# A change to a kernel

A Trainium2 kernel in raw Bass. Each change is traced through the code before it is run; then its result is given, and at the end why.

## The inputs

From the reference program:

~~~python
D_MODEL = 1024
BATCH = 1
SEQ = 1024
DEPTH = 1
DEC_BATCH = 8
DEC_SEQ = 1
PAST_LEN = 4096
PAGE_SIZE = 128
D_MIX = D_MODEL
NSA_WIDTH = D_MIX // 2
SSM_WIDTH = D_MIX - NSA_WIDTH
HEAD_DIM = 64
N_HEADS = NSA_WIDTH // HEAD_DIM
N_KV = 2
GQA = N_HEADS // N_KV
KV_WIDTH = N_KV * HEAD_DIM
N_BRANCH = 3
CMP_BLOCK = 32
SEL_BLOCK = 64
CMP_PER_SEL = SEL_BLOCK // CMP_BLOCK
N_SEL = 16
WINDOW = 512
WIN_QBLOCK = 128
SEL_QCHUNK = 32
SSM_GROUP = 16
N_SSM_GROUPS = SSM_WIDTH // SSM_GROUP
SSM_STATE = 64
N_BUCKETS = 32
MAX_DISTANCE = 128
N_MEM = 256
MEM_HEADS = 4
MEM_HEAD_DIM = 128
MEM_WIDTH = MEM_HEADS * MEM_HEAD_DIM
D_FF = -(-(8 * D_MODEL) // (3 * 256)) * 256
EPS = 1e-6
NEG = -1e30
TINY = 1e-30
FORCE = 1e4
SCALE = HEAD_DIM ** -0.5
MEM_SCALE = MEM_HEAD_DIM ** -0.5
OFF_KVC = NSA_WIDTH
OFF_KVS = OFF_KVC + 2 * KV_WIDTH
OFF_KVW = OFF_KVS + 2 * KV_WIDTH
OFF_GATE = OFF_KVW + 2 * KV_WIDTH
OFF_U = OFF_GATE + N_HEADS * N_BRANCH
IN_COLS = OFF_U + SSM_WIDTH
~~~

The reference program's inputs, by name, type and shape:

~~~text
x_prompt: float32 [1, 1024, 1024]
x_sample: float32 [8, 1, 1024]
cache_kv_cmp: float32 [1, 320, 128, 2, 2, 64]
cache_kv_sel: float32 [1, 320, 128, 2, 2, 64]
cache_kv_win: float32 [1, 8, 512, 2, 2, 64]
state_ssm_re: float32 [1, 8, 32, 64]
state_ssm_im: float32 [1, 8, 32, 64]
cache_mem_kv: float32 [1, 8, 256, 2, 4, 128]
page_table: int32 [8, 32]
mem_prompt: float32 [1, 256, 1024]
w_in: float32 [1, 1024, 1816]
w_out: float32 [1, 1024, 1024]
norm_g: float32 [1, 6, 1024]
grp_norm_g: float32 [1, 1024]
cmp_pos: float32 [1, 2, 32, 64]
cmp_proj: float32 [1, 2, 64, 64]
rel_bias: float32 [32, 8]
ssm_a_re: float32 [1, 32, 64]
ssm_a_im: float32 [1, 32, 64]
ssm_b_re: float32 [1, 32, 64, 16]
ssm_b_im: float32 [1, 32, 64, 16]
ssm_c_re: float32 [1, 32, 16, 64]
ssm_c_im: float32 [1, 32, 16, 64]
ssm_d: float32 [1, 512]
ssm_log_dt: float32 [1, 32]
glu_w: float32 [1, 512, 512]
glu_b: float32 [1, 512]
mem_norm_g: float32 [1, 1024]
xq: float32 [1, 1024, 512]
xkv: float32 [1, 1024, 1024]
xo: float32 [1, 512, 1024]
ffn_wi: float32 [1, 1024, 5632]
ffn_wo: float32 [1, 2816, 1024]
~~~

## The kernel

This version passes the check below. Parts that the changes do not touch are left out, as marked.

~~~python
from contextlib import ExitStack
from math import log, pi
import numpy as np
import concourse.bass as bass
from concourse import mybir
F32 = mybir.dt.float32
F32R = mybir.dt.float32r
I32 = mybir.dt.int32
U32 = mybir.dt.uint32
ALU = mybir.AluOpType
ACT = mybir.ActivationFunctionType
X = mybir.AxisListType.X
P = 128
D = 1024
KD = D // P
T = 1024
NT = T // P
DB = 8
TC = T + DB
CH = TC // 3
HD = 64
NH = 8
NKV = 2
GQ = NH // NKV
KVC = 3 * 2 * NKV * HD
NG = 3 * NH
OFF_U = NH * HD + KVC + NG
CB = 32
WIN = 512
PAST = 4096
PAGE = 128
NPAGE = PAST // PAGE
NSB = PAST // 64
PICK = 13
SLOTS = PICK + 2
PARAM_DMAS = 9
ROWS = 8
LINES = 64 // ROWS
SL = SLOTS * LINES
SK = SL + 1
GAT0 = [11, 11, 10]
NPAIR = 16
L4 = 4
NC = T // L4
NF = 22
DFF = NF * P
FG = 3
NGRP = -(-NF // FG)
FFN_ITEMS = 2 * NF + 4 * NGRP
XH = 4
NM = 256
EPS = 1e-6
TINY = 1e-30
SC = HD ** -0.5
NEG = -1e30 / SC
FLOOR = -1e20 / SC
XSC = P ** -0.5
QS = 4
AHEAD = 2
NPM = AHEAD + 1
VL = T + P - 1
def bucket_ranges():
    n = np.arange(T)
    big = 16 + (np.log(np.maximum(n, 16).astype(np.float32) / 16) / log(8) * 16).astype(np.int32)
    b = np.where(n < 16, n, np.minimum(big, 31))
    return [(int(v), int(np.argmax(b == v)), int(T - 1 - np.argmax(b[::-1] == v))) for v in np.unique(b)]
def token_tile(i):
    return (i * P, P) if i < NT else (T, DB)
def attention_units():
    out = []
    for i in range(NT):
        out.append((i, 0, 0, 0, 4 * (i + 1)))
        for h in range(NH):
            out.append((i, h, 1, 0, P * (i + 1)))
            k0 = max(0, i - 4) * P
            out.append((i, h, 2, k0, P * (i + 1) - k0))
    return out
SUMS_AT = 2
BETWEEN = {SUMS_AT + 3 * 4 * DB + 1 + 2 * b: [("sT", b), ("sP", b)] for b in range(DB)}
BETWEEN.update({122: ["sc"], 124: ["sps", "scT"], 127: ["sov", "ix1"], 130: ["ix2"]})
def ffn_items():
    items = []
    for grp in range(NGRP):
        for k in group_tiles(grp):
            items += [("g", k), ("u", k)]
        items += [("o", grp, m) for m in range(0, 8, 2)]
    return items
def group_tiles(grp):
    return range(grp * FG, min(NF, (grp + 1) * FG))
GLU_AFTER = {4: 2, 9: 3}
def unit_number(i, h, br):
    return i * (2 * NH + 1) + (2 * h + br if br else 0)
def residual_plan(n):
    order = []
    for i in range(NT + 3):
        if i <= NT:
            order.append((f"b{n}", i))
        if i >= 2:
            order.append((f"f{n}", i - 2))
    return order
def psum_plan():
# ... lines 102 to 114 left out
    for a in range(n + AHEAD + 1):
        if a < n:
            order.append(("SC", a))
        if AHEAD <= a < n + AHEAD:
            order.append(("TR", a - AHEAD))
        if a > AHEAD:
            order.append(("PV", a - AHEAD - 1))
        order += BETWEEN.get(a, [])
    order += [("glu", m, c) for m in range(2) for c in range(2)]
# ... lines 124 to 149 left out
def hymba_step(nc, x_prompt, x_sample, cache_kv_cmp, cache_kv_sel, cache_kv_win, state_ssm_re, state_ssm_im,
# ... lines 151 to 155 left out
    U = psum_plan()
    AT = attention_units()
    ctx = ExitStack()
    with ctx:
        def sb(name, shape, dt=F32):
            return ctx.enter_context(nc.sbuf_tensor(name, shape, dt))
        def sem(name):
            return ctx.enter_context(nc.semaphore(name))
# ... lines 164 to 195 left out
        A = sb("A", [P, 49504])
        def at(first, *shape):
            n = int(np.prod(shape))
            v = A[:, first:first + n]
            if len(shape) == 2:
                v = v.rearrange("p (a b) -> p a b", b=shape[1])
            elif len(shape) == 3:
                v = v.rearrange("p (a b c) -> p a b c", b=shape[1], c=shape[2])
            elif len(shape) == 4:
                v = v.rearrange("p (a b c d) -> p a b c d", b=shape[1], c=shape[2], d=shape[3])
            return v
        def exact(name, first, *shape, dt=F32R):
            v = nc.alloc_sbuf_tensor_at(name, [P, int(np.prod(shape))], dt, offset=arena_at + 4 * first)[:, :]
            if len(shape) == 2:
                v = v.rearrange("p (a b) -> p a b", b=shape[1])
            return v
        qT = at(0, 4, TC)
        vkeep = at(4128, NT, 2 * P)
        kTd = exact("kTd", 6176, 2 * NKV, T, dt=F32)
        kH = exact("kH", 33056, 2 * NKV, T)
        kL = exact("kL", 6176, 2 * NKV, T)
        qS = exact("qS", 43296, QS, P)
# ... lines 218 to 224 left out
        NS = 4
# ... lines 226 to 236 left out
        H = at(18464, NC + 1, 2, NPAIR)
        CP = at(37152, 2, NPAIR, 5, 32)
# ... lines 239 to 242 left out
        WT = at(44896, 2, NPAIR, P)
# ... lines 244 to 260 left out
        SQ = at(37152, 4, TC)
        RS = at(41280, TC)
# ... lines 263 to 267 left out
        BT = at(18464, NH, T)
        far = at(37152, NH, P)
        Pm = at(38176, NPM, T)
        PT = at(41248, 2, T)
# ... lines 272 to 331 left out
        PS = ctx.enter_context(nc.psum_tensor("PS", [P, 8, 512], F32))
        def slot(key):
            s = U[key] % 4
            return PS[:, 2 * s:2 * s + 2, :].rearrange("p a b -> p (a b)")
        def chunked(key):
            s = U[key] % 4
            return PS[:, 2 * s:2 * s + 2, 0:CH]
        bias_dram = nc.dram_tensor("bias_by_distance", [NH, VL], F32, kind="Internal").ap()
        win_row = nc.dram_tensor("new_window_row", [DB, 256], F32, kind="Internal").ap()
        sel_row = nc.dram_tensor("new_selected_row", [DB, 256], F32, kind="Internal").ap()
        filled = sem("filled")
# ... lines 343 to 435 left out
        def full(eng, key):
            eng.wait_ge(filled, U[key] + 1)
        def read_out(eng, key):
            eng.wait_ge(emptied[U[key] % 4], U[key] // 4 + 1)
        def free(ins, key):
            ins.then_inc(emptied[U[key] % 4], 1)
        class Own:
            def __init__(self, eng, s):
                self.eng, self.sem, self.n = eng, s, 0
            def step(self, ins):
                ins.then_inc(self.sem, 1)
                self.n += 1
            def settle(self):
                self.eng.wait_ge(self.sem, self.n)
            def then(self, ins):
                self.step(ins)
                self.settle()
# ... lines 453 to 481 left out
        NWO = 8
        def parts_at(n):
            return (wHm[n % 2], wLm[n % 2]) if n < NWO else (wH[n % 2], wL[n % 2])
        def last_unit(item):
            return ("wf", item[1], item[2] + 1, 1) if item[0] == "o" else item + (1,)
        def group_size(item):
            return len(group_tiles(item[1])) * 2 * P if item[0] == "o" else KD * P
# ... lines 489 to 512 left out
        def _(pe):
            item = [0]
            def open_(key):
                if U[key] >= 4:
                    pe.wait_ge(emptied[U[key] % 4], U[key] // 4)
                return slot(key)
            def mm(out, lhsT, rhs, start=True, stop=True):
                return nc.tensor.matmul(out, lhsT=lhsT, rhs=rhs, start=start, stop=stop, skip_group_check=True)
            def tr(out, in_):
                b, n = in_.base_partition(), in_.shape[0]
                return nc.tensor.transpose(out, in_, ident[b:b + n, b:b + n])
            def next_weights():
                it = item[0]
                item[0] += 1
                pe.wait_ge(w_loaded[it % NS], 16 * (it // NS + 1))
                return wring[:, it % NS]
            def dense(stage, tiles, kts, rhs):
                for m in tiles:
                    a, b = (stage, m, 0), (stage, m, 1)
                    open_(a)
                    open_(b)
                    outs = [chunked(a)[:, 0], chunked(a)[:, 1], chunked(b)[:, 0]]
                    k, last = 0, sum(kts) - 1
                    for n, kt in enumerate(kts):
                        w = next_weights()
                        for kk in range(kt):
                            r = rhs(k)
                            for c in range(3):
                                ins = mm(outs[c], w[:, kk], r[:, c * CH:(c + 1) * CH], k == 0, k == last)
                                if k == last and c >= 1:
                                    ins.then_inc(filled, 1)
                            k += 1
            def exact_products(outs, wh, wl, xh, xl, first, last):
                for n, (w, x) in enumerate(((wl, xh), (wh, xl), (wh, xh))):
                    for c in range(3):
                        ins = mm(outs[c], w, x[:, c * CH:(c + 1) * CH], first and n == 0, last and n == 2)
                        if last and n == 2 and c >= 1:
                            ins.then_inc(filled, 1)
            pe.wait_ge(consts, 5)
            pe.wait_ge(params, 16 * PARAM_DMAS)
            s = open_("par")
            tr(s[:, 0:104], prow[0:104])
            tr(s[:, 104:120], dtrow[0:NPAIR])
            tr(s[:, 128:128 + NPAIR], drow[0:NPAIR]).then_inc(filled, 1)
            def norm_transposes(i):
                n = token_tile(i)[1]
                pe.wait_ge(xn_ready, i + 1)
                s = open_(("n1", i))
                for k in range(KD):
                    ins = tr(s[:, k * P:k * P + n], xin[0:n, i % 2, k * P:(k + 1) * P])
                ins.then_inc(filled, 1)
            def kv_transposes(i):
                pe.wait_ge(prod_ready, i + 1)
                s = open_(("kT", i))
                for br in range(2):
                    tr(s[:, br * P:(br + 1) * P], kvst[:, i % 2, 256 * (br + 1):256 * (br + 1) + P])
                for c in range(2):
                    ins = mm(s[:, 256 + 4 * c:260 + 4 * c], cprod[:, i % 2, c * P:(c + 1) * P], block_of[:, :])
                ins.then_inc(filled, 1)
            norm_transposes(0)
            norm_transposes(1)
            pe.wait_ge(wkv_in, 16)
            for i in range(NT + 1):
                c0, n = token_tile(i)
                read_out(pe, ("n1", i))
                s = open_(("kv", i))
                for k in range(KD):
                    mm(s[0:n, 0:512], hT[:, k, c0:c0 + n], wkv[:, k, 0:512], k == 0, k == KD - 1)
                    ins = mm(s[0:n, 512:KVC + NG], hT[:, k, c0:c0 + n], wkv[:, k, 512:KVC + NG], k == 0, k == KD - 1)
                ins.then_inc(filled, 1)
                if i + 2 <= NT:
                    norm_transposes(i + 2)
                if i:
                    kv_transposes(i - 1)
            read_out(pe, ("kT", NT - 1))
            s = open_("cproj")
            mm(s[:, 0:32], pblk[:, 0], csum[:, 0])
            mm(s[0:32, 32:32 + P], csum[:, 1], pblk[:, 1]).then_inc(filled, 1)
            pe.wait_ge(c_in, 64)
            s = open_("C")
            for n in range(8):
                ins = tr(s[0:HD, n * P:(n + 1) * P], craw[:, n])
            ins.then_inc(filled, 1)
            s = open_("h0")
            for part in range(2):
                for j in range(NPAIR):
                    c = (part * NPAIR + j) * DB
                    ins = tr(s[:, c:c + DB], h0row[0:DB, part, j * P:(j + 1) * P])
            ins.then_inc(filled, 1)
            dense("in", range(8), [KD], lambda k: hT[:, k])
            def s5_matrices(j):
                s = open_(("SA", j))
                for part in range(2):
                    tr(s[:, part * P:(part + 1) * P], WT[:, part, j])
                for l in range(L4):
                    for part in range(2):
                        ins = mm(s[32 * l:32 * l + 32, 512 + 32 * l:640], WT[:, part, j, 96:P],
                                 CP[:, part, j, 0:L4 - l].rearrange("p k c -> p (k c)"), part == 0, part == 1)
                ins.then_inc(filled, 1)
            pe.wait_ge(s5_built, 1)
            pe.wait_ge(u_moved, 1)
            s5_matrices(0)
            for j in range(NPAIR):
                if j + 1 < NPAIR:
                    s5_matrices(j + 1)
                read_out(pe, ("SA", j))
                s = open_(("SB", j))
                for part in range(2):
                    mm(s[:, part * NC:(part + 1) * NC], Wm[j % 2][:, part], U2[:, j])
                for part in range(2):
                    mm(s[:, 512 + part * DB:512 + (part + 1) * DB], Wm[j % 2][96:P, part], us3[96:P, j])
                mm(s[:, 528:528 + NC], Tm[j % 2], U2[:, j]).then_inc(filled, 1)
            for i in range(2):
                pe.wait_ge(mem_norm, i + 1)
                s = open_(("mn", i))
                for k in range(KD):
                    ins = tr(s[:, k * P:(k + 1) * P], mrow[:, i, k * P:(k + 1) * P])
                ins.then_inc(filled, 1)
            read_out(pe, ("mn", 0))
            read_out(pe, ("mn", 1))
            for c in range(8):
                w = next_weights()
                s = open_(("mk", c))
                for i in range(2):
                    for k in range(KD):
                        ins = mm(s[:, i * P:(i + 1) * P], memT[:, k, i * P:(i + 1) * P], w[:, k], k == 0, k == KD - 1)
                ins.then_inc(filled, 1)
            pe.wait_ge(s5_states, 1)
            for j in range(NPAIR):
                s = open_(("V", j))
                for part in range(2):
                    ins = mm(s[:, 0:NC], CP[:, part, j, 1:5].rearrange("p k c -> p (k c)"), H[:, 0:NC, part, j],
                             part == 0, part == 1)
                ins.then_inc(filled, 1)
            pe.wait_ge(hs_ready, 1)
            s = open_("ys")
            for j in range(NPAIR):
                q, m = j % 4, j // 4
                for part in range(2):
                    ins = mm(s[32 * q:32 * q + 32, m * DB:(m + 1) * DB], CP[:, part, j, 0], hs[:, part, j],
                             part == 0, part == 1)
            ins.then_inc(filled, 1)
            s = open_("st")
            tr(s[0:32, 0:P], H[:, NC].rearrange("p a j -> p (a j)")).then_inc(filled, 1)
            for q in range(4):
                s = open_(("sst", q))
                for n in range(8):
                    r = q * 8 + n
                    ins = tr(s[0:DB, n * P:(n + 1) * P], hs[:, r // NPAIR, r % NPAIR])
                ins.then_inc(filled, 1)
            for h in range(NH):
                pe.wait_ge(hank_in[h % 2], 16 * (h // 2 + 1))
                s = open_(("bt", h))
                for c in range(2):
                    ins = mm(s[:, c * 512:(c + 1) * 512], flip[:, :], hank[:, h % 2, c * 512:(c + 1) * 512])
                ins.then_inc(filled, 1)
            def compressed_branch(key):
                if key[0] == "sT":
                    b = key[1]
                    pe.wait_ge(summ_ready, b + 1)
                    s = open_(key)
                    for c in range(2):
                        ins = tr(s[:, c * P:(c + 1) * P], summ[:, b, c * P:(c + 1) * P])
                    ins.then_inc(filled, 1)
                elif key[0] == "sP":
                    b = key[1]
                    read_out(pe, ("sT", b))
                    s = open_(key)
                    mm(s[:, 0:P], pblk[:, 0], sTm[b % 2][:, 0])
                    mm(s[:, P:2 * P], sTm[b % 2][:, 1], pblk[:, 1]).then_inc(filled, 1)
                elif key == "sc":
                    read_out(pe, ("sP", DB - 1))
                    read_out(pe, ("sP", DB - 2))
                    pe.wait_ge(qz_ready, 1)
                    s = open_(key)
                    for b in range(DB):
                        ins = mm(s[0:64, 0:P], qz[:, b], kcTs[:, b], b == 0, b == DB - 1)
                    ins.then_inc(filled, 1)
                elif key == "sps":
                    pe.wait_ge(pc_ready, 1)
                    s = open_(key)
                    mm(s[0:64, 0:P], same[:, :], Pc[0:64]).then_inc(filled, 1)
                elif key == "scT":
                    s = open_(key)
                    tr(s[:, 0:64], Pc[0:64]).then_inc(filled, 1)
                elif key == "sov":
                    read_out(pe, "scT")
                    s = open_(key)
                    for b in range(DB):
                        ins = mm(s[:, b * 8:b * 8 + 8], vcs[:, b], PcT[:, b * 8:b * 8 + 8])
                    ins.then_inc(filled, 1)
                elif key == "ix1":
                    pe.wait_ge(phys_ready, 1)
                    s = open_(key)
                    tr(s[0:SLOTS, 0:64], phys[0:64, 0:SLOTS]).then_inc(filled, 1)
                elif key == "ix2":
                    read_out(pe, "ix1")
                    s = open_(key)
                    mm(s[0:SL, 0:64], spread[:, :], p15[0:SLOTS]).then_inc(filled, 1)
            n_at = len(AT)
            for a in range(n_at + AHEAD + 1):
                if a < n_at:
                    i, h, br, k0, nk = AT[a]
                    lo = 64 * (h % 2)
                    s = open_(("SC", a))
                    if br == 0:
                        for h in range(NH):
                            lo, c = 64 * (h % 2), 512 * (h % 2) + h // 2 * CB
                            ins = mm(s[:, c:c + nk], qT[lo:lo + 64, h // 2, i * P:(i + 1) * P],
                                     kcT[lo:lo + 64, h // GQ, 0:nk])
                    else:
                        n = (br - 1) * NKV + h // GQ
                        if a == 1:
                            pe.wait_ge(k_lo, 1)
                        u = i * NH + h
                        if br == 1:
                            pe.wait_ge(q_lo, u + 1)
                        for c in range(0, nk, 512):
                            w = min(512, nk - c)
                            mm(s[:, c:c + w], qS[:, u % QS], kL[:, n, k0 + c:k0 + c + w], True, False)
                            ins = mm(s[:, c:c + w], qS[:, u % QS], kH[:, n, k0 + c:k0 + c + w], False, True)
                    ins.then_inc(filled, 1)
                t = a - AHEAD
                if 0 <= t < n_at:
                    nk = AT[t][4]
                    pe.wait_ge(exp_ready, t + 1)
                    s = open_(("TR", t))
                    if AT[t][2] == 0:
                        for h in range(NH):
                            c = (h % 2 * 4 + h // 2) * nk
                            ins = tr(s[0:nk, h * P:(h + 1) * P], Pm[:, t % NPM, c:c + nk])
                    else:
                        for c in range(0, nk, P):
                            ins = tr(s[:, c:c + P], Pm[:, t % NPM, c:c + P])
                    ins.then_inc(filled, 1)
                t -= 1
                if t >= 0:
                    i, h, br, k0, nk = AT[t]
                    g = h // GQ
                    read_out(pe, ("TR", t))
                    s = open_(("PV", t))
                    if br == 0:
                        for h in range(NH):
                            g = h // GQ
                            ins = mm(s[:, h * HD:(h + 1) * HD], PT[0:nk, t % 2, h * P:(h + 1) * P],
                                     vc[0:nk, g * HD:(g + 1) * HD])
                    else:
                        tiles, c = nk // P, (br - 1) * P + g * HD
                        for n in range(tiles):
                            ins = mm(s[:, 0:HD], PT[:, t % 2, n * P:(n + 1) * P], vkeep[:, k0 // P + n, c:c + HD],
                                     n == 0, n == tiles - 1)
                    ins.then_inc(filled, 1)
                for key in BETWEEN.get(a, []):
                    compressed_branch(key)
            pe.wait_ge(gelu_ready, 1)
            dense("glu", range(2), [4], lambda k: yF[:, k])
            pe.wait_ge(nbuf_in, 16 * 3 * DB)
            for b in range(DB):
                s = open_(("wT", b))
                for j in range(4):
                    ins = tr(s[:, j * P:(j + 1) * P], nbuf[:, b, j, 0:P])
                ins.then_inc(filled, 1)
            for b in range(DB - 4, DB):
                read_out(pe, ("wT", b))
            s = open_("wS")
            for b in range(DB):
                ins = mm(s[0:64, 0:512], qz[:, b], kTw[:, b], b == 0, b == DB - 1)
            ins.then_inc(filled, 1)
            pe.wait_ge(pw_ready, 1)
            s = open_("wP")
            for j in range(4):
                ins = tr(s[:, j * 64:(j + 1) * 64], Pw[0:64, j * P:(j + 1) * P])
            ins.then_inc(filled, 1)
            read_out(pe, "wP")
            s = open_("wO")
            for b in range(DB):
                for j in range(4):
                    ins = mm(s[:, b * 8:b * 8 + 8], nbuf[:, b, j, P:2 * P], PTw[:, j, b * 8:b * 8 + 8], j == 0, j == 3)
            ins.then_inc(filled, 1)
            for n in range(2 * DB):
                b, g = n // 2, n % 2
                pe.wait_ge(gat[n % 3], 16 * GAT0[n % 3] + 16 * 2 * (n // 3 + 1))
                s = open_(("gT", b, g))
                for r in range(ROWS):
                    c = r * SK if r < 4 else 512 + (r - 4) * SK
                    ins = tr(s[0:HD, c:c + SK], gring[0:SK, n % 3, r * 256 + g * HD:r * 256 + (g + 1) * HD])
                ins.then_inc(filled, 1)
                if n in GLU_AFTER:
                    dense("glu", [GLU_AFTER[n]], [4], lambda k: yF[:, k])
            for n in range(2 * DB - 4, 2 * DB):
                read_out(pe, ("gT", n // 2, n % 2))
            s = open_("gS")
            for b in range(DB):
                for half in range(2):
                    ins = mm(s[0:64, half * 512:half * 512 + 4 * SK], qz[:, b],
                             kTs[:, b, 4 * half:4 * half + 4].rearrange("p r c -> p (r c)"), b == 0, b == DB - 1)
            ins.then_inc(filled, 1)
            pe.wait_ge(pw_ready, 2)
            s = open_("gP")
            for r in range(ROWS):
                ins = tr(s[0:SK, r * 64:(r + 1) * 64], Ps[0:64, r])
            ins.then_inc(filled, 1)
            read_out(pe, "gP")
            pe.wait_ge(vs_ready, 2 * DB)
            s = open_("gO")
            for n in range(2 * DB):
                b, g = n // 2, n % 2
                c = b * 8 + 4 * g
                for r in range(ROWS):
                    ins = mm(s[64 * g:64 * g + 64, c:c + 4], Vs[0:SK, n, r], PTs[0:SK, r, c:c + 4],
                             r == 0, r == ROWS - 1)
            ins.then_inc(filled, 1)
            read_out(pe, "sov")
            read_out(pe, "wO")
            read_out(pe, "gO")
            for key, brs in (("oT0", (0, 1)), ("oT1", (2,))):
                s = open_(key)
                for br in brs:
                    for h in range(NH):
                        g = h // GQ
                        c = g * 512 + (br % 2) * 256 + (h % GQ) * HD
                        ins = tr(s[0:DB, c:c + HD],
                                 osT[64 * g:64 * g + 64, br].rearrange("p (b h) -> p h b", h=NH)[:, h])
                ins.then_inc(filled, 1)
            for i in range(NT + 1):
                n = token_tile(i)[1]
                pe.wait_ge(on_ready, i + 1)
                s = open_(("n0", i))
                for k in range(4):
                    src = oN[:, i, k * P:(k + 1) * P] if i < NT else oS[0:DB, 0, k * P:(k + 1) * P]
                    ins = tr(s[:, k * P:k * P + n], src)
                ins.then_inc(filled, 1)
            pe.wait_ge(sq_ready, 1)
            for c in range(2):
                s = open_(("ss", c))
                for n in range(2 - c):
                    for k in range(4):
                        c0 = (2 * c + n) * CH
                        ins = mm(chunked(("ss", c))[:, n], ones[:, :], SQ[:, k, c0:c0 + CH], k == 0, k == 3)
                ins.then_inc(filled, 1)
            for m in range(8):
                item[0] += 1
                pe.wait_ge(w_lo, m + 1)
                a, b = ("wo", m, 0), ("wo", m, 1)
                open_(a)
                open_(b)
                outs = [chunked(a)[:, 0], chunked(a)[:, 1], chunked(b)[:, 0]]
                for k in range(KD):
                    if m == 0 and (k == 0 or k >= 4):
                        pe.wait_ge(m_lo, 1 if k == 0 else k - 2)
                    exact_products(outs, wHm[m % 2][:, k * P:(k + 1) * P], wLm[m % 2][:, k * P:(k + 1) * P],
                                   mH[:, k], mL[k], k == 0, k == KD - 1)
            def residual(n):
                for m in (6, 7):
                    for c in range(2):
                        read_out(pe, ("wf", NGRP - 1, m, c) if n == 3 else ({1: "wo", 2: "xo"}[n], m, c))
                for i in range(NT + 3 if n < 3 else NT + 1):
                    if i <= NT:
                        c0, r = token_tile(i)
                        s = open_((f"b{n}", i))
                        for k in range(KD):
                            ins = tr(s[0:r, k * P:(k + 1) * P], yT[:, k, c0:c0 + r])
                        ins.then_inc(filled, 1)
                    if i >= 2 and n < 3:
                        c0, r = token_tile(i - 2)
                        pe.wait_ge(res_norm, (n - 1) * (NT + 1) + i - 1)
                        s = open_((f"f{n}", i - 2))
                        for k in range(KD):
                            ins = tr(s[:, k * P:k * P + r], tb[0:r, i % 2, k * P:(k + 1) * P])
                        ins.then_inc(filled, 1)
            residual(1)
            pe.wait_ge(mkv_in, 16)
            s = open_("mT")
            for h in range(XH):
                for i in range(2):
                    ins = tr(s[:, (2 * h + i) * P:(2 * h + i + 1) * P], mkv[:, i, h * P:(h + 1) * P])
            ins.then_inc(filled, 1)
            for i in range(NT - 3, NT + 1):
                read_out(pe, ("f1", i))
            dense("xq", range(4), [KD], lambda k: hT[:, k])
            for b in range(DB):
                pe.wait_ge(kst_in[b % 2], 16 * (b // 2 + 1))
                s = open_(("xT", b))
                for h in range(XH):
                    for i in range(2):
                        ins = tr(s[:, (2 * h + i) * P:(2 * h + i + 1) * P], kst[:, b % 2, i, h * P:(h + 1) * P])
                ins.then_inc(filled, 1)
            for b in range(DB - 4, DB):
                read_out(pe, ("xT", b))
            pe.wait_ge(qxz_ready, 1)
            s = open_("xS")
            for b in range(DB):
                for h in range(XH):
                    ins = mm(s[0:32, 0:NM], qxz[:, h, b], kTm[:, b, h], b + h == 0, b + h == DB + XH - 2)
            ins.then_inc(filled, 1)
            pe.wait_ge(px_ready, 1)
            s = open_("xP")
            for i in range(2):
                ins = tr(s[:, i * 32:(i + 1) * 32], Pxs[0:32, i * P:(i + 1) * P])
            ins.then_inc(filled, 1)
            read_out(pe, "xP")
            pe.wait_ge(vm_in, 16 * DB)
            s = open_("xO")
            for b in range(DB):
                for h in range(XH):
                    for i in range(2):
                        ins = mm(s[:, h * DB + b:h * DB + b + 1], Vm[:, b, i, h * P:(h + 1) * P],
                                 PTxs[:, i, b * XH + h:b * XH + h + 1], i == 0, i == 1)
            ins.then_inc(filled, 1)
            read_out(pe, "mT")
            for i in range(NT + 3):
                if i < NT:
                    s = open_(("XS", i))
                    for h in range(XH):
                        ins = mm(s[:, h * NM:(h + 1) * NM], q2T[:, h, i * P:(i + 1) * P], mkT[:, h])
                    ins.then_inc(filled, 1)
                if 2 <= i < NT + 2:
                    t = i - 2
                    pe.wait_ge(px_ready, t + 2)
                    s = open_(("XT", t))
                    for c in range(8):
                        ins = tr(s[:, c * P:(c + 1) * P], Px[:, t % 3, c * P:(c + 1) * P])
                    ins.then_inc(filled, 1)
                if i >= 3:
                    t = i - 3
                    read_out(pe, ("XT", t))
                    s = open_(("XO", t))
                    for h in range(XH):
                        for c in range(2):
                            ins = mm(s[:, h * P:(h + 1) * P], mkv[:, c, 512 + h * P:512 + (h + 1) * P],
                                     PTx[:, t % 2, (2 * h + c) * P:(2 * h + c + 1) * P], c == 0, c == 1)
                    ins.then_inc(filled, 1)
            read_out(pe, "xO")
            for i in range(NT - 2, NT):
                read_out(pe, ("XO", i))
            dense("xo", range(8), [4], lambda k: q2T[:, k])
            residual(2)
            pe.wait_ge(h_lo, NT + 1)
            for it, tile in enumerate(ffn):
                pe.wait_ge(w_lo, NWO + it + 1)
                wh, wl = wH[it % 2], wL[it % 2]
# ... lines 954 to 982 left out
        def _(pool):
# ... lines 984 to 1046 left out
            pool.wait_ge(k_hi, 1)
            g.tensor_tensor(kL, kTd, kH, ALU.subtract).then_inc(k_lo, 1)
            pool.wait_ge(pline_ready, 1)
            pool_c = cache_kv_cmp[0].rearrange("n (a r) c g d -> (n a) (r c g d)", r=ROWS)
            pool.wait_ge(mkv_out, 16)
            def past_line(n):
                if n >= 3:
                    pool.wait_ge(gat_used, n - 2)
                pool.indirect_dma_start(out=gring[:, n % 3], out_offset=None, in_=pool_c,
                                        in_offset=bass.IndirectOffsetOnAxis(ap=pline[:, n // DB, n % DB:n % DB + 1], axis=0))\
                    .then_inc(gat[n % 3], 16)
            def weigh_line(n):
                k, b = n // DB, n % DB
                if n + 1 < 4 * DB:
                    past_line(n + 1)
                if b == 0:
                    if k:
                        pool.wait_ge(weighted, n)
                    for c in range(2):
                        pool.dma_start(posB[:, :, c * HD:(c + 1) * HD],
                                       bass.AP(cmp_pos.tensor, (c * CB + k * ROWS) * HD,
                                               [[0, P], [HD, ROWS], [1, HD]])).then_inc(posB_in, 16)
# ... lines 1069 to 1090 left out
            def gather(n):
                b, gg = n // 2, n % 2
                col = b * 8 + 4 * gg
                pool.indirect_dma_start(out=gring[0:SL, n % 3], out_offset=None, in_=pool_s,
                                        in_offset=bass.IndirectOffsetOnAxis(ap=line[:, col:col + 1], axis=0))\
                    .then_inc(gat[n % 3], 16)
                pool.dma_start(gring[SL:SK, n % 3, 0:256], sel_row[b:b + 1]).then_inc(gat[n % 3], 16)
# ... lines 1098 to 1147 left out
        def _(act):
            own = Own(act, act_own)
            a_ = nc.scalar
            def f(out, in_, func=ACT.Copy, **kw):
                return a_.activation(out, in_, func, **kw)
# ... lines 1153 to 1178 left out
            def mean_square(i):
                n = token_tile(i)[1]
                act.wait_ge(x_in[i % 2], 16 * (i // 2 + 1))
                own.then(f(junk[0:n], xin[0:n, i % 2], ACT.Square, accum_out=st[0:n, i:i + 1]))
                f(st[0:n, 16 + i:17 + i], st[0:n, i:i + 1], ACT.Sqrt, scale=1.0 / D, bias=eps_c[0:n]).then_inc(rt_ready, 1)
# ... lines 1184 to 1240 left out
            def dense_out(stage, m, dst):
                for c in range(2):
                    key = (stage, m, c)
                    full(act, key)
                    if c == 0:
                        ins = f(dst[:, 0:2 * CH].rearrange("p (a n) -> p a n", a=2), chunked(key))
                    else:
                        ins = f(dst[:, 2 * CH:TC], chunked(key)[:, 0])
                    free(ins, key)
# ... lines 1250 to 1253 left out
            def s5_out(j):
                key = ("SA", j)
                full(act, key)
                if j >= 2:
                    full(act, ("SB", j - 2))
                s = slot(key)
                own.step(f(Wm[j % 2].rearrange("p a c -> p (a c)"), s[:, 0:256]))
                for l in range(L4):
                    ins = f(Tm[j % 2][32 * l:32 * l + 32, 32 * l:P], s[32 * l:32 * l + 32, 512 + 32 * l:640])
                    free(ins, key) if l == L4 - 1 else own.step(ins)
# ... lines 1264 to 1276 left out
            own.settle()
            f(kH, kTd).then_inc(k_hi, 1)
            full(act, "st")
            own.step(f(st_rows[0:32], slot("st")[0:32, 0:P]))
# ... lines 1281 to 1293 left out
            def softmax_rows(n, src_ready, stat, x, s, scale=SC):
                act.wait_ge(src_ready, n)
                f(x, x, ACT.Exp, bias=st[0:s, 33:34], scale=scale, accum_out=st[0:s, 34:35]).then_inc(stat, 1)
# ... lines 1297 to 1319 left out
            def weights_hi(n):
                item, it = split[n]
                act.wait_ge(w_loaded[it % NS], 16 * (it // NS + 1))
                if n >= 2:
                    full(act, last_unit(split[n - 2][0]))
                size = group_size(item)
                f(parts_at(n)[0][:, 0:size], wRaw[:, it % NS, 0:size]).then_inc(w_hi, 1)
            act.wait_ge(y_ready, 1)
            f(yF, yF, ACT.Gelu_apprx_tanh).then_inc(gelu_ready, 1)
            act.wait_ge(states_out, 64)
            n_at = len(AT)
            def queries_hi(u):
                i, h = u // NH, u % NH
                lo = 64 * (h % 2)
                if u >= QS:
                    full(act, ("SC", unit_number((u - QS) // NH, (u - QS) % NH, 2)))
                f(qS[lo:lo + 64, u % QS], qT[lo:lo + 64, h // 2, i * P:(i + 1) * P]).then_inc(q_hi, 1)
            for u in range(2):
                queries_hi(u)
            for a in range(n_at + AHEAD + 1):
                if a < n_at:
                    i, h, br, _, nk = AT[a]
                    if br == 1 and i * NH + h + 2 < NT * NH:
                        queries_hi(i * NH + h + 2)
                if a < n_at and br == 0:
                    act.wait_ge(c_raw, i + 1)
                    f(Pm[:, a % NPM, 0:NH * nk], Pm[:, a % NPM, 0:NH * nk], ACT.Exp, scale=SC).then_inc(exp_ready, 1)
                elif a < n_at:
                    r = a % 8 + (40 if br == 2 and i >= 4 else 0)
                    read_out(act, ("SC", a))
                    f(Pm[:, a % NPM, 0:nk], Pm[:, a % NPM, 0:nk], ACT.Exp, bias=st[:, r:r + 1], scale=-1.0,
                      accum_out=st[:, 16 + a % 8:17 + a % 8]).then_inc(exp_ready, 1)
                t = a - AHEAD
                if 0 <= t < n_at:
                    key, nk = ("TR", t), AT[t][4]
                    full(act, key)
                    if t >= 2:
                        full(act, ("PV", t - 2))
                    rows, w = (nk, NH * P) if AT[t][2] == 0 else (P, nk)
                    free(f(PT[0:rows, t % 2, 0:w], slot(key)[0:rows, 0:w]), key)
                for key in BETWEEN.get(a, []):
                    compressed_branch(key)
            def glu_out(m):
                for c in range(2):
                    key = ("glu", m, c)
                    full(act, key)
                    if c == 0:
                        ins = f(oF[:, m, 0:2 * CH].rearrange("p (a n) -> p a n", a=2), chunked(key), ACT.Sigmoid,
                                bias=cols[:, 64 + m:65 + m])
                    else:
                        ins = f(oF[:, m, 2 * CH:TC], chunked(key)[:, 0], ACT.Sigmoid, bias=cols[:, 64 + m:65 + m])
                    free(ins, key)
# ... lines 1372 to 1415 left out
            def input_hi(i):
                c0, r = token_tile(i)
                read_out(act, ("f2", i))
                f(hH[:, :, c0:c0 + r], hRaw[:, :, c0:c0 + r]).then_inc(h_hi, 1)
# ... lines 1420 to 1439 left out
                def first(i):
                    r = token_tile(i)[1]
                    full(act, (f"b{n}", i))
                    own.then(f(junkR[0:r], slot((f"b{n}", i))[0:r], ACT.Square, accum_out=st[0:r, i:i + 1]))
                    f(st[0:r, 16 + i:17 + i], st[0:r, i:i + 1], ACT.Sqrt, scale=1.0 / D, bias=eps_c[0:r]).then_inc(res_stat, 1)
# ... lines 1445 to 1506 left out
        def _(dve):
            own = Own(dve, dve_own)
            v = nc.vector
            def tt(out, a, b, op=ALU.mult):
                return v.tensor_tensor(out, a, b, op)
# ... lines 1512 to 1525 left out
            def whole(o):
                return [(o, lambda x: x)]
            def bcast(col, shape, axis=-1):
                return col.unsqueeze(axis).to_broadcast(shape)
# ... lines 1530 to 1533 left out
            def normalise(i):
                n = token_tile(i)[1]
                c0 = token_tile(i)[0]
                dve.wait_ge(rt_ready, i + 1)
                own.then(v.reciprocal(st[0:n, 32 + i:33 + i], st[0:n, 16 + i:17 + i]))
                v.tensor_scalar(xin[0:n, i % 2], xin[0:n, i % 2], st[0:n, 32 + i:33 + i], None, ALU.mult).then_inc(xn_ready, 1)
                full(dve, ("n1", i))
                s = slot(("n1", i)).rearrange("p (k t) -> p k t", k=KD)[:, :, 0:n]
                free(tt(hT[:, :, c0:c0 + n], s, bcast(cols[:, 0:8], [P, KD, n])), ("n1", i))
# ... lines 1543 to 1549 left out
            TWO_PI = [6.28125, 0.0019350051879882812, 3.0199159819567e-07]
# ... lines 1551 to 1629 left out
            def halves(dst):
                return [(dst(g)[64 * g:64 * g + 64], lambda x, g=g: x[64 * g:64 * g + 64]) for g in range(2)]
# ... lines 1632 to 1697 left out
            def advance(dst, src, n, m):
                shape = [P, m, 2, 2 * NPAIR]
                mat = turn[:, n].rearrange("p a b j -> p a (b j)").unsqueeze(1).to_broadcast(shape)
                own.then(tt(r1[:, 0:m],
                            src.rearrange("p m b j -> p m (b j)").unsqueeze(2).to_broadcast(shape), mat))
                own.then(tt(dst, dst, r1[:, 0:m, :, 0:NPAIR], ALU.add))
                own.then(tt(dst, dst, r1[:, 0:m, :, NPAIR:], ALU.add))
# ... lines 1705 to 1742 left out
            def softmax_in(out, x, bias, release=None):
                ins = v.tensor_tensor_reduce(out=out, in0=x, in1=bias, scale=1.0, scalar=FLOOR, op0=ALU.add,
                                             op1=ALU.max, accum_out=st[0:64, 32:33])
                if release:
                    free(ins, release)
                    read_out(dve, release)
                v.tensor_scalar(st[0:64, 33:34], st[0:64, 32:33], -SC, None, ALU.mult).then_inc(pw_raw, 1)
            def softmax_out(n, x):
                dve.wait_ge(pw_exp, n)
                own.then(v.tensor_scalar(st[0:64, 35:36], st[0:64, 34:35], TINY, None, ALU.max))
                own.then(v.reciprocal(st[0:64, 36:37], st[0:64, 35:36]))
                return v.tensor_scalar(x, x, st[0:64, 36:37], None, ALU.mult)
# ... lines 1755 to 1816 left out
            dve.wait_ge(far_ready, NH)
            n_at = len(AT)
            def queries_lo(u):
                i, h = u // NH, u % NH
                lo = 64 * (h % 2)
                dve.wait_ge(q_hi, u + 1)
                tt(qS[64 - lo:128 - lo, u % QS], qT[lo:lo + 64, h // 2, i * P:(i + 1) * P], qS[lo:lo + 64, u % QS],
                   ALU.subtract).then_inc(q_lo, 1)
            for u in range(2):
                queries_lo(u)
            for a in range(n_at + AHEAD + 1):
                if a < n_at:
                    i, h, br = AT[a][0:3]
                    if br == 1 and i * NH + h + 2 < NT * NH:
                        queries_lo(i * NH + h + 2)
                t = a - AHEAD - 1
                if t + 1 >= 0 and t + 1 < n_at:
                    rn = (t + 1) % 8
                    dve.wait_ge(exp_ready, t + 2)
# ... lines 1836 to 1840 left out
                    else:
                        own.step(v.tensor_scalar(st[:, 24 + rn:25 + rn], st[:, 16 + rn:17 + rn], TINY, None, ALU.max))
                if a < n_at:
                    i, h, br, k0, nk = AT[a]
                    r = a % 8
# ... lines 1846 to 1848 left out
                    if a >= NPM:
                        full(dve, ("TR", a - NPM))
                    x0 = T - P - i * P
                    mx = st[:, r:r + 1]
# ... lines 1853 to 1865 left out
                    else:
# ... lines 1867 to 1872 left out
                        free(v.tensor_tensor_reduce(out=Pm[:, a % NPM, done:nk], in0=s[:, done:nk], in1=bias, scale=-SC,
                                                    scalar=start, op0=ALU.add, op1=ALU.min,
                                                    accum_out=mx if not done else st[:, 40 + r:41 + r]), key)
                if t + 1 >= 0 and t + 1 < n_at:
                    own.settle()
                    if AT[t + 1][2] == 0:
# ... lines 1879 to 1881 left out
                if t >= 0:
                    i, h, br, k0, nk = AT[t]
                    key = ("PV", t)
                    r = t % 8
                    full(dve, key)
# ... lines 1887 to 1894 left out
                    else:
                        read_out(dve, ("PV", unit_number(i, h, br - 1)))
                        dve.wait_ge(dve_gate, t + 1)
                        free(v.scalar_tensor_tensor(o, p_, w, o, ALU.mult, ALU.add), key)
                if t + 1 >= 0 and t + 1 < n_at:
                    own.settle()
                    i, h, br = AT[t + 1][0:3]
# ... lines 1902 to 1975 left out
            def weights_lo(n):
                item, it = split[n]
                dve.wait_ge(w_hi, n + 1)
                size = group_size(item)
                wh, wl = parts_at(n)
                tt(wl[:, 0:size], wRaw[:, it % NS, 0:size], wh[:, 0:size], ALU.subtract).then_inc(w_lo, 1)
# ... lines 1982 to 2000 left out
                def add(i):
                    r = token_tile(i)[1]
                    key = (f"b{n}", i)
                    dve.wait_ge(res_stat, base + i + 1)
                    own.then(v.reciprocal(st[0:r, 9 + i % 2:10 + i % 2], st[0:r, 16 + i:17 + i]))
                    if i >= 2:
                        dve.wait_ge(*((res_sum, base + i - 1) if n < 3 else (out_ready, i - 1)))
                    free(v.scalar_tensor_tensor(dtmp[0:r, i % 2], slot(key)[0:r], st[0:r, 9 + i % 2:10 + i % 2], grow[0:r],
                                                ALU.mult, ALU.mult), key)
                    read_out(dve, key)
                    tt(x1[0:r, i], x1[0:r, i], dtmp[0:r, i % 2], ALU.add).then_inc(res_sum if n < 3 else out_ready, 1)
                def scale(i):
                    r = token_tile(i)[1]
                    dve.wait_ge(res_stat2, base + i + 1)
                    own.then(v.reciprocal(st[0:r, 11 + i % 2:12 + i % 2], st[0:r, 48 + i:49 + i]))
                    if i >= 2:
                        full(dve, (f"f{n}", i - 2))
                    v.tensor_scalar(tb[0:r, i % 2], x1[0:r, i], st[0:r, 11 + i % 2:12 + i % 2], None, ALU.mult)\
                        .then_inc(res_norm, 1)
                def forward(i):
                    c0, r = token_tile(i)
                    key = (f"f{n}", i)
                    full(dve, key)
                    free(tt((hT if n == 1 else hRaw)[:, :, c0:c0 + r], slot(key).rearrange("p (k t) -> p k t", k=KD)[:, :, 0:r],
                            bcast(cols[:, 16 * n:16 * n + 8], [P, KD, r])), key)
                def input_lo(i):
                    c0, r = token_tile(i)
                    dve.wait_ge(h_hi, i + 1)
                    tt(hL[:, :, c0:c0 + r], hRaw[:, :, c0:c0 + r], hH[:, :, c0:c0 + r], ALU.subtract).then_inc(h_lo, 1)
# ... lines 2030 to 2114 left out
_INPUTS = ["x_prompt", "x_sample", "cache_kv_cmp", "cache_kv_sel", "cache_kv_win", "state_ssm_re", "state_ssm_im",
# ... lines 2116 to 2118 left out
_OUTPUTS = [(1, T, D), (DB, 1, D), (1, 1, T, 2, NKV, HD), (1, 1, T, 2, NKV, HD), (1, 1, WIN, 2, NKV, HD),
            (1, 1, 32, 64), (1, 1, 32, 64), (1, 1, NM, 2, XH, P), (1, DB, 1, 2, NKV, HD), (1, DB, 1, 2, NKV, HD),
            (1, DB, WIN, 2, NKV, HD), (1, DB, 32, 64), (1, DB, 32, 64)]
def kernel(**inputs):
# ... lines 2123 to 2126 left out
    for name in _INPUTS:
        a = np.ascontiguousarray(inputs[name])
        arrays[f"in_{name}"] = a
        args.append(nc.dram_tensor(f"in_{name}", a.shape, mybir.dt.from_np(a.dtype), kind="ExternalInput").ap())
    for i, shape in enumerate(_OUTPUTS):
        args.append(nc.dram_tensor(f"out_{i}", shape, F32, kind="ExternalOutput").ap())
# ... lines 2133 to 2136 left out
~~~

## The check

Each version is built for the chip and then run in the instruction-level simulator with its race detector on. The run must end, and the outputs must be finite and agree with the reference within bounds. A version can fail by a data race, a semaphore race, a deadlock, NaN or inf, wrong values, a read of memory that it has not written, or a refusal by the build. The simulator fills memory that was never written with NaN and refuses most reads of bytes that still belong to an earlier tile.

## Change 1, to the kernel above

~~~diff
--- before.py
+++ after.py
@@ -710,6 +710,8 @@
                     s = open_(key)
                     mm(s[0:SL, 0:64], spread[:, :], p15[0:SLOTS]).then_inc(filled, 1)
             n_at = len(AT)
+            def keep_busy(s):
+                mm(s[:, 512:1024], kH[:, 0, 0:P], kH[:, 0, 0:512])
             for a in range(n_at + AHEAD + 1):
                 if a < n_at:
                     i, h, br, k0, nk = AT[a]
@@ -735,8 +737,10 @@
                 t = a - AHEAD
                 if 0 <= t < n_at:
                     nk = AT[t][4]
+                    s = open_(("TR", t))
+                    for _ in range(2 if a < n_at - 1 else 0):
+                        keep_busy(s)
                     pe.wait_ge(exp_ready, t + 1)
-                    s = open_(("TR", t))
                     if AT[t][2] == 0:
                         for h in range(NH):
                             c = (h % 2 * 4 + h // 2) * nk
@@ -749,8 +753,10 @@
                 if t >= 0:
                     i, h, br, k0, nk = AT[t]
                     g = h // GQ
+                    s = open_(("PV", t))
+                    if a < n_at - 1:
+                        keep_busy(s)
                     read_out(pe, ("TR", t))
-                    s = open_(("PV", t))
                     if br == 0:
                         for h in range(NH):
                             g = h // GQ
~~~

### Trace

1. The hunks in order.
 - Hunk 1 adds `keep_busy(s)`, one matmul into `s[:, 512:1024]` (the second bank of a slot) with stationary `kH[:, 0, 0:P]` and moving `kH[:, 0, 0:512]`. It has no increment.
 - Hunk 2 moves `open_(("TR", t))` above the `exp_ready` wait, with two calls between them while `a < n_at - 1`.
 - Hunk 3 moves `open_(("PV", t))` above `read_out(pe, ("TR", t))`, with one call between them under the same guard.

2. Operand legality. `kH` comes from `exact(...)` and is F32R; `qS` is F32R too. The passing score matmul pairs `qS` with `kH` in the same roles, up to 512 columns. The new one has K=128, M=128, N=512, and 512 fp32 values are exactly 2 KiB. The Trainium skill's PSUM page bounds one matmul output to one bank, and columns 512 to 1023 of a two-bank slot are precisely bank 2s+1. The operands are legal.

3. Is `kH` written before its first new read? ScalarE runs `f(kH, kTd).then_inc(k_hi, 1)`. Pool waits `k_hi` and increments `k_lo` after the subtract. PE waits `k_lo >= 1` at a=1, since AT[1] is (0,0,1,...).
 - a=0 and a=1: t is -2 and -1, so no call is made.
 - a=2: t=0, the first calls, after the `k_lo` wait in PE program order.
 The conversion covers all 4×1024 columns, so columns 0:512 exist even while i=0. All 128 partitions are contracted by the passing scores as well, so the data there is finite. The subtract writes `kL` over `kTd` at 6176, apart from `kH` at 33056 to 37151.

4. Is `kH` still alive at the last new read? n_at = 8·17 = 136. The guard allows a ≤ 134, and the last score matmul, ("SC", 135), is issued at a=135 and reads `kH` again. A later owner of the arena that waits for that score thereby waits for every added read, as matmuls complete in order. Printed neighbours are `BT`, ending at 26656, and `far`, starting at 37152; neither overlaps. Could a hidden writer reuse only the n=0 plane earlier, after the scores of h=3 in tile 7? Those lines are left out, and nothing printed shows it.

5. Slot ownership. `open_` waits `emptied[U % 4] >= U // 4`, so the prior owner's reader has finished before the new write. Both moved opens precede the calls. At a=2, the first call lands in the slot of ("TR", 0) after that wait; at a=3, ("PV", 0) likewise; a middle trip such as a=60 uses ("TR", 58) and ("PV", 57) the same way. The bank of one slot is never another live slot's bank, so ScalarE or VectorE reading the other three slots does not meet this write.

6. What remains in the second bank?
 - TR with br=0: eight transposes fill all 1024 columns of rows 0:nk, and ScalarE copies `[0:rows, 0:1024]` with rows = nk. All of it is overwritten.
 - TR with br≥1: ScalarE copies 0:nk. For nk=128 the second bank is not read; for nk=1024 (i=7) columns 512 onward are transposed over; for the 640-wide window, columns 512:640 are.
 - PV: results sit in 0:64 or 0:512, both in bank 0.
 An open question is the accumulate bits. The skill says `first_mm` clears bits for the whole bank, but no group is open there at that moment: the call comes before the slot's first real instruction. Later owners begin with start=True, or a transpose with the same flags as before, onto a bank where earlier scores had also left bits set.

7. Counts. `keep_busy` adds nothing to `filled`, so `U[key] + 1` stays in step. `full` for TR or PV follows a later matmul or transpose on PE; the skill's TensorE page says matmuls finish in program order, so the added write is finished when ScalarE (TR) or VectorE (PV) reads. The overwriting transposes are on the same queue.

8. Can the exchanged waits lock? For TR, PE formerly waited `exp_ready` then `emptied`; now the reverse. Between them there are only matmuls that signal nobody, so the set of conditions before the next signal is the same. The PV pair is identical in kind: neither wait depends on something PE issues between them. No cycle comes from it, and no semaphore is cleared or incremented differently.

9. Names. `s` is rebound to the opened slot before use; the `_` loop variable is local and not called. At a=135 and beyond, the count is `range(0)`, and the waits still happen.

10. Weighing. No fault was followed to a failure. The riskiest new access is the read of `kH` at a=2 through 134, closed at the front by `pe.wait_ge(k_lo, 1)` and at the back by the guard `a < n_at - 1`. The residual doubt is an unprinted early reuse of that plane. The forecast is that the version passes.

Verdict before the run: it passes the check (chance of passing: 93 in 100).

### Result

The version passed the check. It also gave the right result on a Trainium2 chip.

## Why change 1 passed

A near version failed with a data race:

~~~text
RaceCondition: Single-core race (core 0)
WRITE(A) without proper synchronization with prior op READ(kH_50) which is PE instruction #3022, but this WRITE is only synchronized with PE instructions through #3020. The current op is SDMA packets on HWDGE queue of SP (qSPDynamicHW) engines 0,1,2,3,4,5,6,7,8,9,10,11,12,13,14,15 (#26 on engine 0).
Prior Instruction I-4317 :  PE Matmult out=[dt.float32@PS_set+1536:[[4096, 128], [1, 512]]] in=[dt.float32r@kH_50_set:[[4096, 128], [1, 512]], dt.float32r@kH_50_set:[[4096, 128], [1, 128]]] start_tensor_calc=True stop_tensor_calc=True tile_size=(128, 128) tile_position=(0, 0) 
[cut]
~~~

From that version to this one:

~~~diff
--- before.py
+++ after.py
@@ -739,5 +739,5 @@
                     nk = AT[t][4]
                     s = open_(("TR", t))
-                    for _ in range(2):
+                    for _ in range(2 if a < n_at - 1 else 0):
                         keep_busy(s)
                     pe.wait_ge(exp_ready, t + 1)
@@ -755,5 +755,6 @@
                     g = h // GQ
                     s = open_(("PV", t))
-                    keep_busy(s)
+                    if a < n_at - 1:
+                        keep_busy(s)
                     read_out(pe, ("TR", t))
                     if br == 0:
~~~

The new matmuls read `kH[:, 0, 0:P]` and `kH[:, 0, 0:512]`. The easiest break is at the end of the loop, where later data is loaded over `kH`. The last ordinary reader is the score ("SC", 135), issued first in the trip `a = 135`, since `n_at` is 136.

`range(2 if a < n_at - 1 else 0)` and `if a < n_at - 1:` keep the last added read at `a = 134`. TensorE matmuls complete in order (TensorE page), so a writer that waits for ("SC", 135) also waits for every added read.

The near version lacked both guards and made ten more calls: three each at `a` = 135, 136 and 137, and one at 138. All come after the last score. Its message names a PE `Matmult` reading `kH_50` for both operands, writing `PS_set+1536`, the second bank of slot 1. An SP DMA's WRITE was ordered only with PE instructions through #3020, while that read was #3022. Likely it is a call of `a = 135`, just past the score that the DMA's wait covers; the DMA and its wait are left out.

The message decides the race. The printed guards and in-order completion explain the pass.

The trace in hindsight. The forecast was right. Step 4 decided it: the guard stops at 134, ("SC", 135) reads `kH` afterwards, and a writer that waits for that score covers the added reads. Recounting `n_at`, the slot columns, the arena ranges and the first call at `a = 2` gives the same values.

Step 4 rested on left-out lines for the later owner of `kH`. The near message shows that one exists, an SP DMA, and the pass settles for the simulator the doubt about an early reuse of the n=0 plane. The open question of step 6 on accumulate bits is settled by the right result on the chip as well.

To carry over. When filler matmuls that read an existing buffer are added to a pipelined loop, compare the last filler read with the last read that the buffer's next writer waits for, drain trips included.
